# Two-layer block: gated feed-forwards, linear recurrence, forget-gated attention, memory cross-attention

A Trainium2 kernel in raw Bass for eight cores, and a series of changes to it. Each change is traced through the code, then its result is given.

The kernel processes 4096 positions in eight tiles of 512, with features on the partitions. Two Python generators emit the program: `stream_f` runs the feed-forward jobs and `stream_m` runs the memory, recurrence and attention mixers, and "dep" entries checked against `self.done` order them per tile. TensorE accumulates into eight PSUM banks, shared out as the rings `pF`, `pS` and `pO`; ScalarE does the table functions, VectorE the elementwise work and scans, and DMAs bring in tiles and weights. Each `Buf` records its last writer and its readers as semaphore tokens in the order of emission, so a ring buffer is safe only if its last read is emitted before the next write to it.

## The inputs

The reference program's inputs, by name, type and shape, before any split over the cores:

~~~text
x: float32 [8, 4096, 1024]
mem: float32 [8, 256, 1024]
mem_norm_g: float32 [1024]
mem_w_kv: float32 [1024, 512]
mem_k_norm_g: float32 [64]
ffn1_norm_g: float32 [2, 1024]
ffn1_w_in: float32 [2, 1024, 5632]
ffn1_w_out: float32 [2, 2816, 1024]
mix_norm_g: float32 [2, 1024]
mix_w_out: float32 [2, 1024, 1024]
memq_norm_g: float32 [2, 64]
ffn2_norm_g: float32 [2, 1024]
ffn2_w_in: float32 [2, 1024, 5632]
ffn2_w_out: float32 [2, 2816, 1024]
lru_w_in: float32 [1, 1024, 1792]
lru_conv_w: float32 [1, 4, 768]
lru_conv_b: float32 [1, 768]
lru_w_rg: float32 [1, 12, 64, 64]
lru_b_rg: float32 [1, 768]
lru_w_ig: float32 [1, 12, 64, 64]
lru_b_ig: float32 [1, 768]
lru_lambda: float32 [1, 768]
fox_w_in: float32 [1, 1024, 2572]
fox_b_f: float32 [1, 12]
fox_q_norm_g: float32 [1, 64]
fox_k_norm_g: float32 [1, 64]
~~~

## The kernel

This version passes the check below. Parts that the changes do not touch are left out, as marked.

~~~python
import contextlib
import itertools
import numpy as np
import concourse.bass as bass
import concourse.mybir as mybir
from concourse.bass_utils import run_bass_kernel_spmd
F32 = mybir.dt.float32
BF16 = mybir.dt.bfloat16
AF = mybir.ActivationFunctionType
ALU = mybir.AluOpType
D = 1024
S = 4096
DFF = 2816
NMEM = 256
HD = 64
MIXW = 768
KC = D // 128
FC = DFF // 128
EPS = 1e-6
S_TILES = S // 512
TT = 512
HALF = 0.5
class Buf:
    __slots__ = ("ap", "lw", "rd", "name", "al", "n")
    def __init__(self, ap, name=""):
        self.ap = ap if isinstance(ap, bass.AP) else ap[:]
        self.lw = None
        self.rd = {}
        self.name = name
        self.al = ()
class Q:
    def __init__(self, name, sem, is_pe=False):
        self.name = name
        self.sem = sem
        self.is_pe = is_pe
        self.count = 0
        self.prog = []
        self.waited = {}
        self.dma_sems = []
        self.dma_vals = []
        self.dma_toks = []
        self.dma_next = 0
        self.t = 0.0
LAT = 0.12
class FW:
    def __init__(self, nc, stack, n_dma_sems):
# ... lines 47 to 50 left out
        for name, is_pe in (("pe", True), ("act", False), ("dve", False), ("pool", False), ("sp", False)):
            sem = stack.enter_context(nc.semaphore(f"prog_{name}"))
            self.q[name] = Q(name, sem, is_pe)
        for name, n in n_dma_sems.items():
            q = self.q[name]
            for i in range(n):
                q.dma_sems.append(stack.enter_context(nc.semaphore(f"dma_{name}_{i}")))
                q.dma_vals.append(0)
                q.dma_toks.append(None)
    def _tokens(self, reads, writes):
# ... lines 61 to 66 left out
        for b in writes:
# ... lines 68 to 70 left out
            for o in b.al:
                if o.lw is not None:
                    yield o.lw
                yield from o.rd.values()
    def ready(self, reads, writes):
        t = 0.0
        for tok in self._tokens(reads, writes):
            if tok[3] > t:
                t = tok[3]
        return t + LAT
    def _deps(self, q, reads, writes, extra=()):
# ... lines 82 to 96 left out
        return t
    def op(self, qname, fn, reads=(), writes=(), signal=True, cost=0.3):
        q = self.q[qname]
        t = self._deps(q, reads, writes)
        q.t = max(q.t, t) + cost
        if signal:
            q.count += 1
            tok = (q.sem, q.count, q, q.t)
        else:
            tok = (q.sem, q.count + 1, q, q.t)
        q.prog.append(("op", fn, signal))
        for b in writes:
            b.lw = tok
            b.rd = {}
        for b in reads:
            b.rd[q.name] = tok
# ... lines 113 to 131 left out
    def finish(self):
        for name in ("sp", "act", "pool"):
            q = self.q[name]
            for sem, val in zip(q.dma_sems, q.dma_vals):
                if val > 0 and q.waited.get(id(sem), 0) < val:
                    q.prog.append(("wait", sem, val))
    def replay(self, qname, eng):
        q = self.q[qname]
        for item in q.prog:
            if item[0] == "wait":
                eng.wait_ge(item[1], item[2])
            elif item[0] == "op":
                inst = item[1](eng)
                if item[2]:
                    inst.then_inc(q.sem, 1)
            else:
                eng.dma_start(out=item[1], in_=item[2]).then_inc(item[3], 16)
class Ring:
    def __init__(self, bufs):
        self.bufs = bufs
        self.i = 0
        self.held = None
        self.pend = []
    def next(self):
        while True:
            b = self.bufs[self.i]
            self.i = (self.i + 1) % len(self.bufs)
            if b is not self.held:
                return b
WT_ELEMS = 2048
# ... lines 162 to 185 left out
def pack_weights(inp):
    sp = weight_specs()
    out = np.zeros((len(sp), 128, WT_ELEMS), np.float32)
    for i, (key, src, L, c0, ncols, k0, nk) in enumerate(sp):
# ... lines 190 to 197 left out
        W = inp[src]
        if L is not None:
            W = W[L]
# ... lines 201 to 221 left out
    def fm(a):
        return a.reshape(-1, 128).T
# ... lines 224 to 241 left out
NEG = -240000.0
CB = {"ones": 0, "blk": 128, "ident": 256, "tri": 384, "sel": 512, "_n": 524}
def make_consts():
    cb = np.zeros((128, CB["_n"]), np.float32)
    cb[:, 0:128] = 1.0
    cb[0:64, 128:192] = 1.0
    cb[64:128, 192:256] = 1.0
    cb[:, 256:384] = np.eye(128, dtype=np.float32)
    cb[:, 384:512] = np.where(np.arange(128)[:, None] <= np.arange(128)[None, :], 0.0, NEG)
    for j in range(3):
        for h in range(12):
            cb[32 * j + h, 512 + h] = 1.0
    return {"constb": cb, "ident": np.eye(128, dtype=np.float32)}
def need(rd=(), wr=(), eng="pe"):
    return (eng, rd, wr)
class Prog:
# ... lines 258 to 284 left out
    def sb(self, name, shape, dtype):
        return self.stack.enter_context(self.nc.sbuf_tensor("sb_" + name, shape, dtype))
    def bufs(self, name, n, shape, dtype):
        return [Buf(self.sb(f"{name}{i}", shape, dtype), f"{name}{i}") for i in range(n)]
    def _arena(self, plans):
# ... lines 290 to 293 left out
        for p in plans:
            off = base
            for name, shape, dtype, w in p:
                t = self.nc.alloc_sbuf_tensor_at("sb_" + name, shape, dtype, offset=off)
                placed.append((name, Buf(t, name), off, off + w))
                off += -(-w // 32) * 32
        for name, b, lo, hi in placed:
            b.al = tuple(o for _, o, l2, h2 in placed if o is not b and l2 < hi and lo < h2)
        return {name: b for name, b, _, _ in placed}
    def _alloc(self):
        nc = self.nc
        sb = self.sb
        B = Buf
# ... lines 307 to 318 left out
        self.rstd = self.bufs("rstd", 3, [128, TT], F32)
        self.xnF = []
        for i in range(2):
            xn = sb(f"xnF{i}_", [128, 8, TT], BF16)
            self.xnF.append([B(xn[:, k, :], f"xnF{i}_{k}") for k in range(8)])
        act = sb("act", [128, FC, TT], BF16)
        self.act = [B(act[:, k, :], f"act{k}") for k in range(FC)]
# ... lines 326 to 342 left out
        xn = [(f"xnM{k}", [128, TT], BF16, 1024) for k in range(8)]
        lru = xn + [(f"xbr{c}", [128, TT + 4], F32, 4 * (TT + 4)) for c in range(6)]
        lru += [(f"lt{i}", [128, TT], F32, 2048) for i in range(12)]
        lru += [(f"xcb{i}", [128, TT], BF16, 1024) for i in range(6)]
        lru += [(f"gu{i}", [128, TT], F32, 2048) for i in range(3)]
        fox = [(f"osc{i}", [128, TT], F32, 2048) for i in range(2)]
        fox += [(f"cq{i}", [128, TT], F32, 2048) for i in range(2)]
        fox += [(f"kst{i}", [128, 1024], BF16, 2048) for i in range(3)]
        fox += [(f"vst{i}", [128, 8, 192], BF16, 3072) for i in range(3)]
        fox += [("vtok", [128, 6, 4, 192], BF16, 9216)]
        fox += [(f"qT{c}", [128, TT], BF16, 1024) for c in range(6)]
        fox += [(f"kT{c}", [128, TT], BF16, 1024) for c in range(6)]
        fox += [(f"eq{i}", [128, TT], F32, 2048) for i in range(2)]
        fox += [(f"tm{i}", [128, TT], F32, 2048) for i in range(3)]
        fox += [("cum", [128, TT], F32, 2048), ("chl", [128, TT], BF16, 1024)]
        a = self._arena([lru, fox])
        self.a = a
        self.xnM = [a[f"xnM{k}"] for k in range(8)]
        ring = lambda nm, n: Ring([a[f"{nm}{i}"] for i in range(n)])
        self.lt = [a[f"lt{i}"] for i in range(12)]
        self.xcb = [a[f"xcb{c}"] for c in range(6)]
        self.gu = ring("gu", 3)
        self.kst = ring("kst", 3)
        self.vst = ring("vst", 3)
        self.tm = ring("tm", 3)
        ps = [Buf(self.stack.enter_context(nc.psum_tensor(f"ps{i}", [128, 512], F32)), f"ps{i}") for i in range(8)]
        self.pF = Ring(ps[0:3])
        self.pS = Ring(ps[3:6])
        self.pO = Ring(ps[6:8])
    def vcol(self, key, off=0, p1=128):
        c = self.vc[key] + off
        return self.vecs.ap[0:p1, c:c + 1]
    def cb(self, nm, w=128):
        return self.constb.ap[:, CB[nm]:CB[nm] + w]
    def wtile(self, key, ring):
        fw = self.fw
        _, src, L, c0, ncols, k0, nk = self.wspec[key]
        n = nk * ncols
        idx = self.widx[key]
        wb = ring.next()
        if key in self.wconv:
            self.write_back(ring, 0)
            db = self.wconv[key]
            fw.dma("sp", wb.ap[:, 0:n], db.ap, (db,), (wb,), 256 * n)
        else:
            fw.dma("pool", wb.ap[:, 0:n], self.wts_d[idx, :, 0:n], (), (wb,), 512 * n)
            if key[0] != "kv":
                db = Buf(self.wbf_d[idx, :, 0:n], "wd")
                self.wconv[key] = db
                ring.pend.append((db, wb, n))
            self.write_back(ring, 2)
        return wb, wb.ap[:, 0:n].rearrange("p (k n) -> p k n", k=nk)
    def write_back(self, ring, keep):
        while len(ring.pend) > keep:
            db, wb, n = ring.pend.pop(0)
            self.fw.dma("sp", db.ap, wb.ap[:, 0:n], (wb,), (db,), 256 * n)
    def mm(self, ps, out_ap, lhsT, rhs, start, stop, rd, signal=None, cost=None):
        if cost is None:
            n = 1
            for d in out_ap.shape[1:]:
                n *= d
            cost = n / 2400.0 + 0.003
        self.fw.op("pe", lambda e: e.matmul(out_ap, lhsT, rhs, start=start, stop=stop), rd, [ps],
                   stop if signal is None else signal, cost)
    SETS = {"Tanh": ("A",), "Exp": ("A", "B"), "Ln": ("B",), "Sqrt": ("C",)}
    def actf(self, name, func, out_b, in_b, out_ap=None, in_ap=None, more=(), **kw):
        o = out_b.ap if out_ap is None else out_ap
        i = in_b.ap if in_ap is None else in_ap
        fw = self.fw
        sets = self.SETS.get(name, ())
        cost = 0.1 + i.shape[-1] / 1200.0 + 0.093 * sum(isinstance(v, bass.AP) for v in kw.values())
        if sets and fw.act_set not in sets:
            fw.act_set = sets[0]
            cost += 1.3
        fw.op("act", lambda e: e.activation(o, i, func, **kw), (in_b, *more), [out_b], cost=cost)
    def act_(self, func, *a, **kw):
        self.actf({AF.Exp: "Exp", AF.Tanh: "Tanh", AF.Ln: "Ln", AF.Sqrt: "Sqrt"}.get(func, ""), func, *a, **kw)
    def tt(self, eng, out_b, a_b, b_b, op, out_ap=None, a_ap=None, b_ap=None):
        o = out_b.ap if out_ap is None else out_ap
        a = a_b.ap if a_ap is None else a_ap
        b = b_b.ap if b_ap is None else b_ap
        n = o.shape[-1]
        self.fw.op(eng, lambda e: e.tensor_tensor(o, a, b, op), (a_b, b_b), [out_b],
                   cost=(n + 100) / 960.0 if eng == "dve" else 0.3 + n / 460.0)
    def ts(self, eng, out_b, in_b, s1, s2, op0, op1, out_ap=None, in_ap=None, more=()):
        o = out_b.ap if out_ap is None else out_ap
        i = in_b.ap if in_ap is None else in_ap
        if op1 is None:
            fn = lambda e: e.tensor_scalar(o, i, s1, None, op0)
        else:
            fn = lambda e: e.tensor_scalar(o, i, s1, s2, op0, op1)
        self.fw.op(eng, fn, (in_b, *more), [out_b], cost=(o.shape[-1] + 100) / 960.0)
    def stt(self, out_b, in0_b, scalar, in1_b, op0, op1, out_ap=None, in0_ap=None, in1_ap=None, more=()):
        o = out_b.ap if out_ap is None else out_ap
        a = in0_b.ap if in0_ap is None else in0_ap
        b = in1_b.ap if in1_ap is None else in1_ap
        self.fw.op("dve", lambda e: e.scalar_tensor_tensor(o, a, scalar, b, op0, op1), (in0_b, in1_b, *more),
                   [out_b], cost=(o.shape[-1] + (100 if isinstance(scalar, float) else 180)) / 960.0)
    def copy(self, eng, out_b, in_b, out_ap=None, in_ap=None):
        o = out_b.ap if out_ap is None else out_ap
        i = in_b.ap if in_ap is None else in_ap
        if eng == "act":
            fn = lambda e: e.copy(o, i)
        else:
            fn = lambda e: e.tensor_copy(o, i)
        n = o.shape[-1]
        cost = {"act": 0.1 + n / 1200.0, "dve": (n + 100) / 960.0, "pool": 0.3 + n / 900.0}[eng]
        self.fw.op(eng, fn, [in_b], [out_b], cost=cost)
    def rstd_from(self, ps, out_b, width, n=TT):
        self.act_(AF.Ln, out_b, ps, out_ap=out_b.ap[:, 0:n], in_ap=ps.ap[:, 0:n], bias=self.misc.ap[:, 0:1],
                  scale=1.0 / width, more=(self.misc,))
        self.act_(AF.Exp, out_b, out_b, out_ap=out_b.ap[:, 0:n], in_ap=out_b.ap[:, 0:n], scale=-0.5)
    def ssq(self, src, sqring, ps, k, n=TT):
        sq = sqring.next()
        self.act_(AF.Square, sq, src, out_ap=sq.ap[:, 0:n], in_ap=src.ap[:, 0:n])
        def add():
            yield need((sq,), (ps,) if k == 0 else ())
            self.mm(ps, ps.ap[:, 0:n], self.cb("ones"), sq.ap[:, 0:n], k == 0, k == 7, (sq, self.constb), True)
        return add()
    def norm_apply(self, src, gkey, rstd, dst, n=TT):
        for k in range(8):
            yield need((src[k], rstd), (dst[k],), "dve")
            self.stt(dst[k], src[k], self.vcol(gkey, k), rstd, ALU.mult, ALU.mult, out_ap=dst[k].ap[:, 0:n],
                     in0_ap=src[k].ap[:, 0:n], in1_ap=rstd.ap[:, 0:n], more=(self.vecs,))
    def headnorms(self, items, n=TT):
# ... lines 468 to 473 left out
        for sq in sqs:
            pn = self.pO.next()
            yield need((sq,), (pn,))
            self.mm(pn, pn.ap[:, 0:n], self.cb("blk"), sq.ap[:, 0:n], True, True, (sq, self.constb))
            pns.append(pn)
        rs = []
# ... lines 480 to 484 left out
        for r in rs:
            self.act_(AF.Exp, r, r, out_ap=r.ap[:, 0:n], in_ap=r.ap[:, 0:n], scale=-0.5)
        for (ps, gkey, out_b, out_ap), r in zip(items, rs):
            self.stt(out_b, ps, self.vcol(gkey), r, ALU.mult, ALU.mult, out_ap=out_ap, in0_ap=ps.ap[:, 0:n],
                     in1_ap=r.ap[:, 0:n], more=(self.vecs,))
    def load_x(self, t):
        i = t % 3
        self.fw.dma("sp", self.ht[i][:], self.x_d[:, :, t * TT:(t + 1) * TT].rearrange("k p s -> p k s"),
                    (), self.h[i], 4 * 128 * 8 * TT)
    def pre(self, task, dst):
        _, t, L, nm, mode = task
        h = self.h[t % 3]
        rstd = self.rstd[t % 3]
        if mode == "first":
            ps = self.pS.held = self.pS.next()
            for k in range(8):
                self.act_(AF.Square, dst[k], h[k])
                if k % 2:
                    yield need((dst[k],), (ps,) if k == 1 else ())
                    for kk in (k - 1, k):
                        self.mm(ps, ps.ap, self.cb("ones"), dst[kk].ap, kk == 0, kk == 7, (dst[kk], self.constb), True)
            self.pS.held = None
            self.rstd_from(ps, rstd, D)
        yield from self.norm_apply(h, ("ffn1_norm_g" if nm == "f1" else "ffn2_norm_g", L), rstd, dst)
    def ffn(self, task, xn, nxt, then=None):
        name, t, L, nm, mode = task
        h = self.h[t % 3]
        for g in range(DFF // 256):
            wg_b, wg = self.wtile((nm + "i", L, "g", g), self.wF)
            wu_b, wu = self.wtile((nm + "i", L, "u", g), self.wF)
            for fc in range(2):
# ... lines 516 to 519 left out
                for wb, w, p in ((wg_b, wg, pg), (wu_b, wu, pu)):
                    yield need((wb, xn[0]), (p,))
                    for k in range(8):
                        if k and k % 4 == 0:
                            yield need()
                        self.mm(p, p.ap, w[:, k, sl], xn[k].ap, k == 0, k == 7, (wb, xn[k]))
                    if p is pg:
                        th = self.fth.next()
                        self.act_(AF.Tanh, th, pg, scale=0.5)
                        self.stt(th, th, 1.0, pg, ALU.add, ALU.mult)
                    else:
                        self.tt("dve", self.act[f], th, pu, ALU.mult)
                    if self.left is not None:
                        left, self.left = self.left, None
                        yield from left
            if g == 4 and then is not None:
                then()
        pss = None if mode == "last" else self.pF.next()
        late = None
        py_ring = self.pF
        if pss is not None:
            py_ring = Ring([b for b in self.pF.bufs if b is not pss])
        prep = None
        for oc in range(8):
            py = py_ring.next()
            for half in range(2):
                wb, w = self.wtile((nm + "o", L, oc, half), self.wF)
                yield need((wb, self.act[half * 11 + 10]), (py,))
                for k in range(11):
                    if k and k % 4 == 0:
                        yield need()
                    kk = half * 11 + k
                    self.mm(py, py.ap, w[:, k, :], self.act[kk].ap, kk == 0, kk == FC - 1, (wb, self.act[kk]))
                if half == 1 and late is not None:
                    yield from late
                    late = None
            self.stt(h[oc], py, 0.25, h[oc], ALU.mult, ALU.add)
            if mode == "last":
                self.fw.dma("act", self.out_d[oc, :, t * TT:(t + 1) * TT], h[oc].ap, (h[oc],), (), 4 * 128 * TT)
            else:
                late = self.ssq(h[oc], self.fsq, pss, oc)
            if prep is None:
                prep = nxt()
            elif prep:
                for _ in range(3):
                    step = next(prep, None)
                    if step is None:
                        prep = ()
                        break
                    yield step
        if prep:
            yield from prep
        def end():
            if late is not None:
                yield from late
                self.rstd_from(pss, self.rstd[t % 3], D)
            self.done.add(name)
        self.left = end()
        return prep is not None
    def ffn_pair(self, tasks, nxt, then=None):
        _, _, L, nm, mode = tasks[0]
        hs = [self.h[task[1] % 3] for task in tasks]
        xns = self.xnF
        prep, pss, late = None, None, []
        py_ring = self.pF
        for half in range(2):
            for f in range(half * 11, half * 11 + 11):
                if f == half * 11 or f % 2 == 0:
                    wg_b, wg = self.wtile((nm + "i", L, "g", f // 2), self.wF)
                    wu_b, wu = self.wtile((nm + "i", L, "u", f // 2), self.wF)
                sl = slice((f % 2) * 128, (f % 2) * 128 + 128)
                for i in range(2):
                    pg = self.pF.next()
                    pu = self.pF.next()
                    for wb, w, p in ((wg_b, wg, pg), (wu_b, wu, pu)):
                        yield need((wb, xns[i][0]), (p,))
                        for k in range(8):
                            if k and k % 4 == 0:
                                yield need()
                            self.mm(p, p.ap, w[:, k, sl], xns[i][k].ap, k == 0, k == 7, (wb, xns[i][k]))
                        if p is pg:
                            th = self.fth.next()
                            self.act_(AF.Tanh, th, pg, scale=0.5)
                            self.stt(th, th, 1.0, pg, ALU.add, ALU.mult)
                        else:
                            self.tt("dve", self.act[11 * i + f - half * 11], th, pu, ALU.mult)
                        if self.left is not None:
                            left, self.left = self.left, None
                            yield from left
            if half == 1:
                if then is not None:
                    then()
# ... lines 612 to 615 left out
            for oc in range(8):
                wb, w = self.wtile((nm + "o", L, oc, half), self.wF)
                for i in range(2):
                    py = py_ring.next()
                    yield need((wb, self.act[11 * i + 10]), (py,))
                    for k in range(11):
                        if k and k % 4 == 0:
                            yield need()
                        a = self.act[11 * i + k]
                        self.mm(py, py.ap, w[:, k, :], a.ap, k == 0, k == 10, (wb, a))
                    self.stt(hs[i][oc], py, 0.25, hs[i][oc], ALU.mult, ALU.add)
                    if half == 1 and mode == "last":
                        t = tasks[i][1]
                        self.fw.dma("act", self.out_d[oc, :, t * TT:(t + 1) * TT], hs[i][oc].ap, (hs[i][oc],), (),
                                    4 * 128 * TT)
                    elif half == 1:
                        late.append(self.ssq(hs[i][oc], self.fsq, pss[i], oc))
                        if len(late) > 1:
                            yield from late.pop(0)
                if half == 0:
                    continue
                if prep is None:
                    prep = nxt()
                elif prep:
                    for _ in range(3):
                        step = next(prep, None)
                        if step is None:
                            prep = ()
                            break
                        yield step
        if prep:
            yield from prep
        def end():
            if mode != "last":
                while late:
                    yield from late.pop(0)
                for i in range(2):
                    self.rstd_from(pss[i], self.rstd[tasks[i][1] % 3], D)
                self.pS.held = None
            for task in tasks:
                self.done.add(task[0])
        self.left = end()
        return prep is not None
    def stream_f(self):
        n = S_TILES
        kinds = {"A": (0, "f1", "first"), "C1": (0, "f2", "mid"), "C2": (1, "f1", "mid"), "E": (1, "f2", "last")}
        jobs = [("A", 0, 1), ("A", 2), ("C1", 0, 1), ("C2", 0, 1), ("C1", 2), ("C2", 2), ("E", 0, 1), ("A", 3), ("A", 4),
                ("C1", 3), ("E", 2), ("C2", 3)]
        for u in range(4, n):
            jobs.append(("C1", u))
            if u + 1 < n:
                jobs.append(("A", u + 1))
            jobs.append(("C2", u))
            if u + 1 < n - 1:
                jobs.append(("E", u - 1))
        jobs += [("E", n - 3), ("E", n - 2), ("E", n - 1)]
        before = {"C1": "B", "C2": "C1", "E": "D"}
        loads = {("A", 0, 1): 2, ("A", 3): 4}
        loads.update({("C1", u): u + 1 for u in range(4, n - 1)})
        self.left = None
        ready = False
        side = 0
        def pre(job, side):
            for i, t in enumerate(job[1:]):
                yield from self.pre(((job[0], t), t) + kinds[job[0]], self.xnF[side + i])
        yield from self.pre((("A", 0), 0) + kinds["A"], self.xnF[0])
        self.load_x(1)
        yield from self.pre((("A", 1), 1) + kinds["A"], self.xnF[1])
        self.done.add("begun")
        ready = True
        for j, job in enumerate(jobs):
            kind = job[0]
            tasks = [((kind, t), t) + kinds[kind] for t in job[1:]]
            if not ready:
                if self.left is not None:
                    left, self.left = self.left, None
                    yield from left
                if kind in before:
                    for t in job[1:]:
                        yield ("dep", (before[kind], t))
                if job == ("A", 3):
                    self.load_x(3)
                side = 0
                yield from pre(job, side)
            side2 = 0 if len(job) == 3 or j + 1 < len(jobs) and len(jobs[j + 1]) == 3 else 1 - side
            def nxt():
                if j + 1 == len(jobs):
                    return ()
                job2 = jobs[j + 1]
                if job2[0] in before and any((before[job2[0]], t) not in self.done for t in job2[1:]):
                    return None
                if job2 == ("A", 3) or job2[0] == "A" and self.pS.held is not None:
                    return None
                return pre(job2, side2)
            t3 = loads.get(job)
            then = None if t3 is None else lambda: self.load_x(t3)
            if len(job) == 3:
                ready = yield from self.ffn_pair(tasks, nxt, then)
            else:
                ready = yield from self.ffn(tasks[0], self.xnF[side], nxt, then)
            side = side2
        left, self.left = self.left, None
        yield from left
    def stream_m(self):
        n = S_TILES
        yield ("dep", "begun")
        yield from self.memory()
        order = [("B", 0), ("B", 1), ("B", 2), ("D", 0), ("D", 1), ("D", 2), ("B", 3), ("B", 4)]
        for t in range(3, n):
            order.append(("D", t))
            if t + 2 < n:
                order.append(("B", t + 2))
        for kind, t in order:
            yield ("dep", ("A", t) if kind == "B" else ("C2", t))
            yield from (self.lru(t) if kind == "B" else self.fox(t))
            self.done.add((kind, t))
    def proj(self, wb, w, sl, n0=0):
        ps = self.pS.next()
        yield need((wb, *self.xnM), (ps,))
        for k in range(8):
            self.mm(ps, ps.ap, w[:, k, sl], self.xnM[k].ap, k == 0, k == 7, (wb, self.xnM[k]))
        return ps
    def memory(self):
        fw = self.fw
        hm = self.h[2]
        for k in range(8):
            fw.dma("sp", hm[k].ap[:, 0:NMEM], self.mem_d[k], (), (hm[k],), 4 * 128 * NMEM)
        ps = self.pO.next()
        for k in range(8):
            yield from self.ssq(hm[k], self.msq, ps, k, NMEM)
        rstd = self.rstd[2]
        self.rstd_from(ps, rstd, D, NMEM)
        yield from self.norm_apply(hm, "mem_norm_g", rstd, self.xnM, NMEM)
        xn = self.xnM
        wkb, wk = self.wtile(("kv", 0), self.wM)
        wvb, wv = self.wtile(("kv", 1), self.wM)
        items = []
        for c in range(2):
            ps = self.pS.next()
            yield need((wkb, *xn), (ps,))
            for k in range(8):
                self.mm(ps, ps.ap[:, 0:NMEM], wk[:, k, c * 128:(c + 1) * 128], xn[k].ap[:, 0:NMEM], k == 0, k == 7,
                        (wkb, xn[k]))
            items.append((ps, "mem_k_norm_g", self.mkT, self.mkT.ap[:, c, :]))
        yield from self.headnorms(items, NMEM)
        fw.op("dve", lambda e: e.memset(self.mv.ap, 1.0), writes=[self.mv])
        for nch in range(2):
            ps = self.pS.next()
            yield need((wvb,), (ps,))
            for k in range(8):
                self.mm(ps, ps.ap[:, 0:256], xn[k].ap[:, nch * 128:(nch + 1) * 128], wv[:, k, :], k == 0, k == 7,
                        (wvb, xn[k]))
            for h2 in range(2):
                self.copy("act", self.mv, ps, out_ap=self.mv.ap[:, 2 * nch:2 * nch + 2, 128 * h2:128 * h2 + 64],
                          in_ap=ps.ap[:, 0:256].rearrange("p (c h d) -> p c h d", c=2, h=2)[:, :, h2, :])
    def finalize(self, c, s0, s1):
        rec = self.mrs.next()
        self.act_(AF.Ln, rec, s0, out_ap=rec.ap[0:64, :], in_ap=s0.ap[64:128, :])
        self.act_(AF.Ln, rec, s1, out_ap=rec.ap[64:128, :], in_ap=s1.ap[0:64, :])
        self.act_(AF.Exp, rec, rec, scale=-1.0)
        for s, p in ((s0, slice(0, 64)), (s1, slice(64, 128))):
            self.tt("dve", self.cat[c], s, rec, ALU.mult, out_ap=self.cat[c].ap[p, :], a_ap=s.ap[p, :],
                    b_ap=rec.ap[p, :])
    LAP = 2
    def pairs(self, steps, banks):
        pend = []
        n = len(steps)
        for j in range(n + self.LAP):
            if j < n:
                pend.append((yield from steps[j][0]()))
            if j >= self.LAP:
                i = j - self.LAP
                yield need(pend[i], banks if i == 0 else ())
                steps[i][1](pend[i], i == 0, i == n - 1)
    def cross(self, L):
        for c in range(2):
            banks = (self.pO.next(), self.pO.next())
            steps = []
            for nch in range(2):
                def scores(nch=nch, c=c):
                    ss = (self.pS.next(), self.pS.next())
                    yield need((self.qmn[c],), ss)
                    for h2 in range(2):
                        b = slice(64 * h2, 64 * h2 + 64)
                        self.mm(ss[h2], ss[h2].ap, self.mkT.ap[b, c, nch * 128:(nch + 1) * 128],
                                self.qmn[c].ap[b, :], True, True, (self.mkT, self.qmn[c]),
                                cost=0.21 if h2 == 0 else 0.02)
                    out = []
                    for h2 in range(2):
# ... lines 805 to 808 left out
                def values(p, first, last, nch=nch, c=c, banks=banks):
                    for h2 in range(2):
                        self.mm(banks[h2], banks[h2].ap, self.mv.ap[:, 2 * nch + c, 64 * h2:64 * h2 + 128],
                                p[h2].ap, first, last, (self.mv, p[h2]), True)
                steps.append((scores, values))
            yield from self.pairs(steps, banks)
            self.finalize(6 + c, *banks)
    def out_proj(self, t, L):
        h = self.h[t % 3]
        pss = self.pO.next()
        late = None
        for g in range(4):
            wb, w = self.wtile(("mo", L, g), self.wM)
            for fc in range(2):
# ... lines 823 to 825 left out
                for k in range(8):
                    self.mm(ps, ps.ap, w[:, k, fc * 128:(fc + 1) * 128], self.cat[k].ap, k == 0, k == 7,
                            (wb, self.cat[k]))
                if late is not None:
                    yield from late
                self.tt("dve", h[oc], ps, h[oc], ALU.add)
                late = self.ssq(h[oc], self.msq, pss, oc)
        yield from late
        self.rstd_from(pss, self.rstd[t % 3], D)
    def lru(self, t):
        fw = self.fw
        a = self.a
        yield from self.norm_apply(self.h[t % 3], ("mix_norm_g", 0), self.rstd[t % 3], self.xnM)
        xbr = [a[f"xbr{c}"] for c in range(6)]
        sl = (slice(0, 128), slice(128, 256))
        acc, xcb = {}, {}
        for c in range(6):
            self.copy("pool", xbr[c], self.tail[c], out_ap=xbr[c].ap[:, 0:3], in_ap=self.tail[c].ap[:, 0:3])
        def conv(c):
            acc[c] = self.lt[c]
            self.ts("dve", acc[c], xbr[c], self.vcol("conv_w", c), self.vcol("conv_b", c), ALU.mult, ALU.add,
                    in_ap=xbr[c].ap[:, 0:TT], more=(self.vecs,))
            for tap in range(1, 4):
                yield need((), (), "dve")
                self.stt(acc[c], xbr[c], self.vcol("conv_w", tap * 6 + c), acc[c], ALU.mult, ALU.add,
                         in0_ap=xbr[c].ap[:, tap:tap + TT], more=(self.vecs,))
            xcb[c] = self.xcb[c]
            self.copy("act", xcb[c], acc[c])
        for g in range(3):
            wb, w = self.wtile(("mi", 0, g), self.wM)
            for fc in range(2):
                ps = yield from self.proj(wb, w, sl[fc])
                c = 2 * g + fc
                self.copy("act", xbr[c], ps, out_ap=xbr[c].ap[:, 3:TT + 3])
                self.copy("pool", self.tail[c], xbr[c], out_ap=self.tail[c].ap[:, 0:3], in_ap=xbr[c].ap[:, TT:TT + 3])
                if c > 0:
                    yield from conv(c - 1)
        wb, w = self.wtile(("mi", 0, 6), self.wM)
# ... lines 864 to 869 left out
        yield from self.cross(0)
        def gelu(g):
            wb, w = self.wtile(("mi", 0, g), self.wM)
            for fc in range(2):
                c = 2 * g + fc - 6
                ps = yield from self.proj(wb, w, sl[fc])
                u = self.gu.next()
                self.act_(AF.Square, u, ps)
                self.ts("dve", u, u, 0.044715, 1.0, ALU.mult, ALU.add)
                self.tt("dve", u, u, ps, ALU.mult)
                self.act_(AF.Tanh, u, u, scale=0.7978845608028654)
                self.stt(self.cat[c], u, 1.0, ps, ALU.add, ALU.mult)
        tr, ti, m = {}, {}, {}
        tr_ap = [xbr[c].ap[:, 0:TT] for c in range(6)]
        for half in range(2):
            cs = range(3 * half, 3 * half + 3)
            gb, gw = self.wtile(("gates",), self.wM)
            for c in cs:
                tr[c], ti[c], m[c] = xbr[c], self.lt[6 + c % 3], self.lt[9 + c % 3]
                for j, d, o, key in ((0, tr[c], tr_ap[c], 0), (1, ti[c], ti[c].ap, 6)):
                    ps = self.pS.next()
                    yield need((gb, xcb[c]), (ps,))
                    self.mm(ps, ps.ap, gw[:, 2 * c + j, :], xcb[c].ap, True, True, (gb, xcb[c]))
                    self.act_(AF.Tanh, d, ps, out_ap=o, scale=0.5, bias=self.cL.ap[:, 12 + key + c:13 + key + c],
                              more=(self.cL,))
                self.act_(AF.Exp, m[c], tr[c], in_ap=tr_ap[c], scale=self.cL.ap[:, 6 + c:7 + c],
                          bias=self.cL.ap[:, 6 + c:7 + c], more=(self.cL,))
                self.act_(AF.Exp, tr[c], tr[c], out_ap=tr_ap[c], in_ap=tr_ap[c], scale=self.cL.ap[:, c:c + 1],
                          bias=self.cL.ap[:, c:c + 1], more=(self.cL,))
                self.stt(ti[c], ti[c], 1.0, acc[c], ALU.add, ALU.mult)
            for g in ((3, 4), (5,))[half]:
                yield from gelu(g)
            for c in cs:
                self.act_(AF.Sqrt, m[c], m[c], scale=-0.0625, bias=self.misc.ap[:, 1:2], more=(self.misc,))
            for c in cs:
                yield need((ti[c], m[c]), (), "dve")
                self.tt("dve", ti[c], ti[c], m[c], ALU.mult)
                hst = self.hstate[c]
                fw.op("dve", lambda e, o=acc[c], x0=tr_ap[c], x1=ti[c], hst=hst: e.tensor_tensor_scan(
                    o.ap, x0, x1.ap, hst.ap, ALU.mult, ALU.add), (tr[c], ti[c], hst), [acc[c]], cost=1.25)
                self.copy("pool", hst, acc[c], in_ap=acc[c].ap[:, TT - 1:TT])
                yield need((acc[c],), (), "dve")
                self.tt("dve", self.cat[c], acc[c], self.cat[c], ALU.mult)
        yield from self.out_proj(t, 0)
    def forget(self, t):
# ... lines 915 to 918 left out
        if t > 0:
# ... lines 920 to 923 left out
            yield need((dg,), (pb,))
            self.mm(pb, pb.ap[:, 0:12], self.ones12.ap[p, 0:128], dg.ap[p, 0:12], True, True, (dg, self.ones12))
            o = self.bias.ap[:, 0:4 * t, :]
            b = pb.ap[:, 0:12].unsqueeze(1).broadcast_to([128, 4 * t, 12])
            fw.op("dve", lambda e: e.tensor_tensor(o, o, b, ALU.add), (self.bias, pb), [self.bias],
                  cost=0.15 + t * 0.05)
        wb, w = self.wtile(("mf",), self.wM)
        ps = self.pS.next()
# ... lines 932 to 939 left out
        fw.op("dve", lambda e: e.tensor_tensor_scan(cum.ap[p, :], self.ones12.ap[p, 0:1].broadcast_to([12, TT]), lf.ap[p, :], 0.0, ALU.mult,
                                                     ALU.subtract), (lf, self.ones12), [cum], cost=1.1)
        self.copy("pool", self.cumT, cum, out_ap=self.cumT.ap[p, 0:1], in_ap=cum.ap[p, TT - 1:TT])
        fw.op("dve", lambda e: e.memset(chl.ap[0:96, :], 0.0), writes=[chl], cost=0.6)
        self.copy("dve", chl, cum, out_ap=chl.ap[0:12, :], in_ap=cum.ap[p, :])
        self.tt("dve", cr, cum, chl, ALU.subtract, out_ap=cr.ap[p, :], a_ap=cum.ap[p, :], b_ap=chl.ap[0:12, :])
# ... lines 946 to 1004 left out
        def prep(c):
            for h2 in range(2):
                i = h2
                pb = self.pS.next()
                yield need((chl,), (pb,))
                h = 2 * c + h2
                sel = self.constb.ap[0:96, CB["sel"] + h:CB["sel"] + h + 1].broadcast_to([96, 128])
                self.mm(pb, pb.ap, sel, chl.ap[0:96, :], True, True, (chl, self.constb))
                if t > 0:
                    self.act_(AF.Exp, a[f"eq{i}"], pb)
                self.copy("act", a[f"cq{i}"], pb)
        def load(c, kb0, wk):
            kbuf = self.kst.next()
            vbuf = self.vst.next()
            tiles = range(kb0 // TT, (kb0 + wk) // TT)
            fw.dma("sp", kbuf.ap[:, 0:wk], self.kc_d[c, :, kb0:kb0 + wk], [self.kc_bufs[(c, i)] for i in tiles],
                   [kbuf], 256 * wk)
            fw.dma("sp", vbuf.ap[:, 0:wk // 128, :], self.vc_d[c, :, kb0 // 128:(kb0 + wk) // 128, :],
                   [self.vc_bufs[(c, i)] for i in tiles], [vbuf], 384 * wk)
            return kbuf, vbuf
# ... lines 1025 to 1048 left out
                def values(p, first, last, kc=kc):
                    _, vbuf = kv[(c, kc // 8 * 1024)]
                    for h2 in range(2):
                        self.mm(banks[h2], banks[h2].ap, vbuf.ap[:, kc % 8, 64 * h2:64 * h2 + 128],
                                p[h2].ap, first, last, (vbuf, p[h2]), True)
# ... lines 1054 to 1081 left out
                def values(p, first, last, d=d, q0=q0):
                    for h2 in range(2):
                        self.mm(banks[h2], banks[h2].ap[:, q0:TT],
                                vtok.ap[:, c, d, 64 * h2:64 * h2 + 128], p[h2].ap[:, q0:TT], first,
                                last, (vtok, p[h2]), True)
# ... lines 1087 to 1130 left out
    def _run(self):
# ... lines 1132 to 1138 left out
        def advance(i):
            wait[i] = next(streams[i], None)
            live[i] = wait[i] is not None
        def when(i):
            if not live[i]:
                return None
            if wait[i][0] == "dep":
                if wait[i][1] not in self.done:
                    return None
                advance(i)
                return when(i)
            eng, rd, wr = wait[i]
            return max(fw.ready(rd, wr), 0.0 if eng == "pe" else fw.q[eng].t)
# ... lines 1152 to 1170 left out
            def _(e):
                fw.replay("pe", e)
            @block.scalar
            def _(e):
                fw.replay("act", e)
            @block.vector
            def _(e):
                fw.replay("dve", e)
            @block.gpsimd
            def _(e):
                fw.replay("pool", e)
            @block.sync
            def _(e):
                fw.replay("sp", e)
        self.stack.close()
_CACHE = {}
def host_inputs(inp):
    c = make_consts()
    return {"wts": pack_weights(inp), "vecs": pack_vecs(inp), "constb": c["constb"], "ident": c["ident"]}
def feature_major(a):
    return np.ascontiguousarray(a.T.reshape(8, 128, a.shape[0]), dtype=np.float32)
# ... lines 1192 to 1207 left out
~~~

## The check

Each version is built for the chip and then run in the instruction-level simulator with its race detector on. The run must end, and the outputs must be finite and agree with the reference within bounds. A version can fail by a data race (a PSUM bank conflict among them), a semaphore race, a deadlock, NaN or inf, wrong values, a read of memory that it has not written, or a refusal by the build. The simulator fills memory that was never written with NaN and refuses most reads of bytes that still belong to an earlier tile.

## Change 1, to the kernel above

~~~diff
--- before.py
+++ after.py
@@ -550,7 +550,7 @@
                         yield need()
                     kk = half * 11 + k
                     self.mm(py, py.ap, w[:, k, :], self.act[kk].ap, kk == 0, kk == FC - 1, (wb, self.act[kk]))
-                if half == 1 and late is not None:
+                if half == 0 and late is not None:
                     yield from late
                     late = None
             self.stt(h[oc], py, 0.25, h[oc], ALU.mult, ALU.add)
@@ -647,8 +647,7 @@
             yield from prep
         def end():
             if mode != "last":
-                while late:
-                    yield from late.pop(0)
+                yield from late.pop(0)
                 for i in range(2):
                     self.rstd_from(pss[i], self.rstd[tasks[i][1] % 3], D)
                 self.pS.held = None
~~~

The change moves the deferred `ssq` matmul in `ffn` from after the second half of each `py` accumulation to after the first, and makes `end` in `ffn_pair` drain one entry of `late`. Two things are to be checked: whether `late` in `ffn_pair` holds exactly one generator when `end` runs, and whether `pss` in `ffn` receives all eight matmuls in order while `py`'s open group stays intact.

In `ffn_pair` the list starts empty and grows only under `elif half == 1:`, once for each of eight `oc` and two `i`, so sixteen times. After each append `if len(late) > 1:` pops one entry when two are held. The first append leaves one entry; each of the other fifteen raises the length to two and brings it back to one. When `end` runs, the single entry is `oc` 7 of `pss[1]`, and one `late.pop(0)` emits it ahead of both `rstd_from` calls.

In `ffn`, `late` is None for `oc` 0. During `oc` 1 to 7 the first half emits the matmuls of `oc` 0 to 6, and `end` emits the eighth, with `k == 0` starting and `k == 7` stopping the group. `py_ring` excludes `pss`, and a tensor of 512 fp32 fills one 2 KiB bank. The Trainium skill's page on PSUM says that a starting matmul clears written bits only in its own bank, so `py`'s eleven products stay. The unsignalled half carries `q.count + 1`; matmuls complete in program order (its TensorE page), so whichever matmul signals next covers those reads.

Verdict: it passes the check.

Result: the version passed the check.

## Change 2, on top of change 1

~~~diff
--- before.py
+++ after.py
@@ -359,7 +359,7 @@
         self.a = a
         self.xnM = [a[f"xnM{k}"] for k in range(8)]
         ring = lambda nm, n: Ring([a[f"{nm}{i}"] for i in range(n)])
-        self.lt = [a[f"lt{i}"] for i in range(12)]
+        self.lt = ring("lt", 12)
         self.xcb = [a[f"xcb{c}"] for c in range(6)]
         self.gu = ring("gu", 3)
         self.kst = ring("kst", 3)
@@ -841,7 +841,7 @@
         for c in range(6):
             self.copy("pool", xbr[c], self.tail[c], out_ap=xbr[c].ap[:, 0:3], in_ap=self.tail[c].ap[:, 0:3])
         def conv(c):
-            acc[c] = self.lt[c]
+            acc[c] = self.lt.next()
             self.ts("dve", acc[c], xbr[c], self.vcol("conv_w", c), self.vcol("conv_b", c), ALU.mult, ALU.add,
                     in_ap=xbr[c].ap[:, 0:TT], more=(self.vecs,))
             for tap in range(1, 4):
@@ -884,7 +884,7 @@
             cs = range(3 * half, 3 * half + 3)
             gb, gw = self.wtile(("gates",), self.wM)
             for c in cs:
-                tr[c], ti[c], m[c] = xbr[c], self.lt[6 + c % 3], self.lt[9 + c % 3]
+                tr[c], ti[c], m[c] = xbr[c], self.lt.next(), self.lt.next()
                 for j, d, o, key in ((0, tr[c], tr_ap[c], 0), (1, ti[c], ti[c].ap, 6)):
                     ps = self.pS.next()
                     yield need((gb, xcb[c]), (ps,))
~~~

The change turns `self.lt` into a `Ring` of twelve buffers, from which `conv` draws `acc[c]` and the gate loop draws `ti[c]` and `m[c]`. Two things are to be checked: whether each `acc[c]` keeps its convolution result until the `stt` into `ti[c]` reads it, and whether each `m[c]` survives the scans writing other `acc` buffers until its multiply into `ti[c]`.

In `lru(0)` the six convolutions draw `lt0` to `lt5` for `acc[0]` to `acc[5]`. The gate loop then draws two per `c`: `lt6` to `lt11` for `c` 0 to 2. The ring wraps, and the second half gets `lt0`, `lt1` for `c` 3, `lt2`, `lt3` for `c` 4, and `lt4`, `lt5` for `c` 5. So `m[5]` is `lt5`, which is also `acc[5]`. In that iteration the Exp into `m[c]` is emitted before `self.stt(ti[c], ti[c], 1.0, acc[c], ALU.add, ALU.mult)`. The convolution result of `c` 5 is gone when the `stt` reads it.

`m[4]` is `lt3`, which is `acc[3]`. In the last loop the scan for `c` 3 writes `acc[3]` before `c` 4 multiplies `ti[4]` by `m[4]`, so the multiply takes the scan of `c` 3. The scan for `c` 4 likewise writes `lt4`, which is `ti[5]`.

Each tile draws eighteen, so the next starts six further on and aliases the same way. The tokens order every access, so there is no race; `cat[4]` and `cat[5]` are wrong in every tile and enter `out_proj`.

Verdict: it gives wrong values.

Result: the version gave wrong values.

~~~text
output 0 (8, 4096, 1024): relative error 2.218e+00 (under 2e-2 is asked for); farthest at (4, 3335, 712): 89.69963073730469 for -1.5148954391479492
~~~

## Change 3, on top of change 1

~~~diff
--- before.py
+++ after.py
@@ -677,11 +677,6 @@
         def pre(job, side):
             for i, t in enumerate(job[1:]):
                 yield from self.pre(((job[0], t), t) + kinds[job[0]], self.xnF[side + i])
-        yield from self.pre((("A", 0), 0) + kinds["A"], self.xnF[0])
-        self.load_x(1)
-        yield from self.pre((("A", 1), 1) + kinds["A"], self.xnF[1])
-        self.done.add("begun")
-        ready = True
         for j, job in enumerate(jobs):
             kind = job[0]
             tasks = [((kind, t), t) + kinds[kind] for t in job[1:]]
@@ -717,7 +712,6 @@
         yield from left
     def stream_m(self):
         n = S_TILES
-        yield ("dep", "begun")
         yield from self.memory()
         order = [("B", 0), ("B", 1), ("B", 2), ("D", 0), ("D", 1), ("D", 2), ("B", 3), ("B", 4)]
         for t in range(3, n):
~~~

The change removes the opening `pre` calls, `load_x(1)` and the "begun" dependency, so the first job prepares its tiles inside the loop and `memory` may start at once. Two things are to be checked: whether `memory` keeps its `pS` banks intact until their reads are emitted while `pre` takes banks from that ring, and whether `self.h[1]` is loaded before `pre` reads it.

`pS` has three banks, `ps[3:6]`, and `Ring.next` skips the one in `held`. `memory` keeps two at once, in `items`, until `headnorms` emits its `stt` reads; `pre` keeps one, and emits `rstd_from` in the same step that clears `held`. With tile 0 in `ps3` and `items` in `ps4` and `ps5`, tile 1 gets `ps3` again. If tile 1 asks when `memory` has only `ps4`, it gets `ps5`, and the second item gets `ps3`. No unread bank is handed out here.

For the first job, `("A", 0, 1)`, `ready` is False, "A" is not in `before`, and `yield from pre(job, side)` prepares tile 0 and then tile 1. For tile 1, `h = self.h[t % 3]` is `self.h[1]`, and mode "first" emits a Square of `h[k]`. The diff deletes `self.load_x(1)`. The `loads` of this job fetches tile 2, after `pre`; `memory` fills `self.h[2]`. The first load aimed at `self.h[1]` is tile 4, inside the eighth job. The Square therefore reads a tile of x that was never written, with no writer to wait for.

Verdict: it reads memory that it has not written, or goes out of bounds.

Result: the version read memory that it had not written, or went out of bounds.

~~~text
RuntimeError: Attempt to read data for sbuf tensor sb_hT1_ (id: 13) accessed memory that's uninitialized
~~~
